# A change to a kernel

A Trainium2 kernel in Tile. Each change is traced through the code before it is run; then its result is given, and at the end why.

## The inputs

From the reference program:

~~~python
D_MODEL = 2048
BATCH = 1
SEQ = 256
DEPTH = 1
POOL_WINDOWS = (2, 4, 8, 16)
POOL_GROUPS = 4
POOL_WIDTH = D_MODEL // 2
POOL_GROUP_DIM = POOL_WIDTH // POOL_GROUPS
GLA_HEADS = 4
GLA_KEY_DIM = D_MODEL // 2
GLA_VALUE_DIM = D_MODEL
GLA_HEAD_K = GLA_KEY_DIM // GLA_HEADS
GLA_HEAD_V = GLA_VALUE_DIM // GLA_HEADS
GLA_GATE_RANK = 16
GLA_GATE_TAU = 16.0
GLA_CHUNK = 64
D_FF = -(-8 * D_MODEL // (3 * 256)) * 256
N_BRANCHES = 2
EPS = 1e-6
IN_SIZES = (POOL_WIDTH, GLA_KEY_DIM, GLA_KEY_DIM, GLA_VALUE_DIM, GLA_GATE_RANK, GLA_VALUE_DIM, N_BRANCHES * D_MODEL)
D_IN = sum(IN_SIZES)
DEPTH_2 = 2
MEM_TOKENS = 256
ROPE_THETA = 10000.0
Q_BLOCK = 128
MLA_HEADS = D_MODEL // 256
QK_NOPE_DIM = 128
QK_ROPE_DIM = 64
QK_HEAD_DIM = QK_NOPE_DIM + QK_ROPE_DIM
V_HEAD_DIM = 128
Q_LORA_RANK = D_MODEL // 4
KV_LORA_RANK = D_MODEL // 8
MLA_WIDTH = MLA_HEADS * V_HEAD_DIM
CONV_WIDTH = D_MODEL // 4
CONV_K = 3
MEM_HEADS = 4
MEM_HEAD_DIM = D_MODEL // 16
def setup_inputs(seed=0):
    out = dict(first_inputs(seed))
    for name, value in second_inputs(seed + 1).items():
        if name != "x":
            out[name + "_2"] = value
    return out
def setup_inputs(seed=0):
    import zlib
    import numpy as np
    out = dict(_drawn_inputs(seed))
    spreads = {}
    factors = {'b_branch_gates': 8.0,
     'q_norm_g_2': 8.0,
     'kv_norm_g_2': 8.0,
     'mem_norm_g_2': 8.0,
     'post_norm_g_2': 3.627}
    for name, (base, spread) in spreads.items():
        noise = np.random.default_rng([zlib.crc32(name.encode()), seed]).standard_normal(out[name].shape)
        drawn = base * np.exp(spread * noise) if base else spread * noise
        out[name] = __import__('jax').numpy.asarray(drawn.astype(out[name].dtype))
    for name, factor in factors.items():
        out[name] = (out[name] * factor).astype(out[name].dtype)
    return out
~~~

## The kernel

This version passes the check below. Parts that the changes do not touch are left out, as marked.

~~~python
from contextlib import ExitStack
import numpy as np
import concourse.bacc as bacc
import concourse.bass as bass
import concourse.tile as tile
from concourse import mybir
from concourse.bass_utils import run_bass_kernel_spmd
F32 = mybir.dt.float32
F32R = mybir.dt.float32r
I32 = mybir.dt.int32
U8 = mybir.dt.uint8
AF = mybir.ActivationFunctionType
ALU = mybir.AluOpType
AX = mybir.AxisListType
P = 128
T = 256
D = 2048
EPS = 1e-6
FF = 5632
FF_PARTS = ((0, 16), (16, 16), (32, 12))
LEVELS = (1, 2, 4, 8, 16, 32, 64)
MLA_SCALE = 192.0 ** -0.5
MEM_SCALE = 128.0 ** -0.5
LOOK = 3
SPLIT_BUFS = 5
RAW_BUFS = 3
SLOTS = 32
INV_FREQ = [float.fromhex(s) for s in (
    "0x1.0000000000000p+0 0x1.7ff2220000000p-1 0x1.1feb340000000p-1 0x1.afd1360000000p-2 "
    "0x1.43d1360000000p-2 0x1.e5a8460000000p-3 0x1.6c310e0000000p-3 0x1.111aee0000000p-3 "
    "0x1.99999a0000000p-4 0x1.33281a0000000p-4 0x1.ccab840000000p-5 0x1.59742a0000000p-5 "
    "0x1.030dc60000000p-5 0x1.84869e0000000p-6 0x1.235a720000000p-6 0x1.b4f7e40000000p-7 "
    "0x1.47ae140000000p-7 0x1.eb73600000000p-8 0x1.7089380000000p-8 0x1.145cee0000000p-8 "
    "0x1.9e7c700000000p-9 0x1.36d21a0000000p-9 0x1.d22a500000000p-10 0x1.5d931c0000000p-10 "
    "0x1.0624de0000000p-10 0x1.8929180000000p-11 0x1.26d42c0000000p-11 0x1.ba2e4a0000000p-12 "
    "0x1.4b96c00000000p-12 0x1.f1502a0000000p-13 0x1.74eea60000000p-13 0x1.17a8e40000000p-13"
).split()]
def two_pi_pieces(count):
    from fractions import Fraction
    two_pi = 2 * Fraction(31415926535897932384626433832795028841971693993751, 10 ** 49)
    out, rest = [], two_pi
    for _ in range(count):
# ... lines 43 to 54 left out
VECS = (
    [("mix_pre", 16), ("mix_post", 16), ("ffn_pre", 16), ("ffn_post", 16), ("b_gate", 8),
     ("pool_scale", 8), ("gla", 4), ("bg0", 16), ("bg1", 16)]
    + [(f"{n}{l}", w) for l in range(2) for n, w in
       (("pre", 16), ("post", 16), ("mem", 16), ("qn", 4), ("kvn", 2), ("cw0_", 4), ("cw1_", 4), ("cw2_", 4))]
)
VOFF = {}
# ... lines 62 to 65 left out
NVEC = _o
class Group:
    def __init__(self, name, kind, kt, width, n, host):
        self.name, self.kind, self.kt, self.width, self.n, self.host = name, kind, kt, width, n, host
        self.gk = min(4, kt)
        self.ng = kt // self.gk
def cols(w, spans):
    return np.concatenate([w[:, a:b] for a, b in spans], axis=1)
def plan():
    g = []
    win = lambda i: i["w_in"][0]
    gv = lambda i: np.concatenate([win(i)[:, 5120:5136], win(i)[:, 3072:5120]], axis=1)
    span = lambda o: (lambda i: [win(i)[:, o + 512 * c:o + 512 * c + 512] for c in range(4)])
    g.append(Group("p", "T", 16, 512, 2, lambda i: [win(i)[:, 512 * c:512 * c + 512] for c in range(2)]))
    g.append(Group("gv", "N", 16, 416, 4, lambda i: [gv(i)[:, 416 * c:416 * c + 416] for c in range(4)]))
    g.append(Group("gv4", "N", 16, 400, 1, lambda i: [gv(i)[:, 1664:2064]]))
    g.append(Group("wpool", "G", 4, 256, 2, lambda i: [
        np.concatenate([i["w_pool"][0, 2 * c], i["w_pool"][0, 2 * c + 1]], axis=0) for c in range(2)]))
    g.append(Group("qk", "T", 16, 512, 4, lambda i: [
        win(i)[:, o + 512 * c:o + 512 * c + 512] for c in range(2) for o in (2048, 1024)]))
    g.append(Group("bra", "T", 8, 512, 4, lambda i: [i["w_branch_a"][0][:, 512 * c:512 * c + 512] for c in range(4)]))
    g.append(Group("ga", "T", 16, 512, 4, span(7184)))
    g.append(Group("r", "T", 16, 512, 4, span(5136)))
    g.append(Group("brb", "T", 16, 512, 4, lambda i: [i["w_branch_b"][0][:, 512 * c:512 * c + 512] for c in range(4)]))
    g.append(Group("gb", "T", 16, 512, 4, span(9232)))
    g.append(Group("wout", "T", 16, 512, 4, lambda i: [i["w_out"][0][:, 512 * c:512 * c + 512] for c in range(4)]))
    mem = lambda n, l: (lambda i: [i[n][l]])
    g.append(Group("mk0", "T", 16, 512, 1, mem("w_mk_2", 0)))
    g.append(Group("mv0", "N", 16, 512, 1, mem("w_mv_2", 0)))
    for q, (t0, n) in enumerate(FF_PARTS):
        g.append(Group(f"fu{q}", "T", 16, 512, n // 2, lambda i, t0=t0, n=n: [
            np.concatenate([i["w_ffn_gate"][0][:, t * 128:t * 128 + 256], i["w_ffn_up"][0][:, t * 128:t * 128 + 256]], axis=1)
            for t in range(t0, t0 + n, 2)]))
        g.append(Group(f"fd{q}", "T", n, 512, 4, lambda i, t0=t0, n=n: [
            i["w_ffn_down"][0][t0 * 128:(t0 + n) * 128, 512 * c:512 * c + 512] for c in range(4)]))
    g.append(Group("mk1", "T", 16, 512, 1, mem("w_mk_2", 1)))
    for l in range(2):
        if l == 1:
            g.append(Group("mv1", "N", 16, 512, 1, mem("w_mv_2", 1)))
        w2 = lambda i, l=l: i["w_in_2"][l]
        uq = lambda i, l=l: i["w_uq_2"][l].reshape(512, 8, 192)
        ukv = lambda i, l=l: i["w_ukv_2"][l].reshape(256, 8, 256)
        g.append(Group(f"lat{l}", "N", 16, 416, 2, lambda i, f=w2: [f(i)[:, 0:416], f(i)[:, 416:832]]))
        g.append(Group(f"conv{l}", "T", 16, 512, 3, lambda i, f=w2: [f(i)[:, o:o + 512] for o in (1344, 1856, 832)]))
        g.append(Group(f"uqn{l}", "T", 4, 512, 2, lambda i, f=uq: [
            f(i)[:, 4 * c:4 * c + 4, :128].reshape(512, 512) for c in range(2)]))
        g.append(Group(f"uqr{l}", "N", 4, 512, 1, lambda i, f=uq: [f(i)[:, :, 128:].reshape(512, 512)]))
        g.append(Group(f"ukn{l}", "T", 2, 512, 2, lambda i, f=ukv: [
            f(i)[:, 4 * c:4 * c + 4, :128].reshape(256, 512) for c in range(2)]))
        g.append(Group(f"ukv{l}", "N", 2, 512, 2, lambda i, f=ukv: [
            f(i)[:, 4 * c:4 * c + 4, 128:].reshape(256, 512) for c in range(2)]))
        g.append(Group(f"qm{l}", "T", 16, 512, 1, lambda i, f=w2: [f(i)[:, 2368:2880]]))
        g.append(Group(f"gate{l}", "T", 16, 512, 4, lambda i, f=w2: [
            f(i)[:, 2880 + 512 * c:2880 + 512 * c + 512] for c in (2, 3, 0, 1)]))
        g.append(Group(f"wo{l}", "T", 16, 512, 4, lambda i, l=l: [
            i["w_o_2"][l][:, 512 * c:512 * c + 512] for c in range(4)]))
    return g
def pack(group, inputs):
    out = []
    for w in group.host(inputs):
        w = w.reshape(group.ng, group.gk, P, group.width)
        out.append(w.transpose(0, 2, 1, 3).reshape(group.ng, P, group.gk * group.width))
    return np.ascontiguousarray(np.concatenate(out, axis=0))
def host_arrays(inputs):
    f = {k: np.asarray(v) for k, v in inputs.items()}
    arrays = {"w_" + g.name: pack(g, f) for g in plan()}
    col = lambda v: v.reshape(-1, P).T
    src = {"mix_pre": f["norm_mix_pre"][0], "mix_post": f["norm_mix_post"][0], "ffn_pre": f["norm_ffn_pre"][0],
           "ffn_post": f["norm_ffn_post"][0], "b_gate": f["b_gate"][0], "pool_scale": f["pool_scale"][0],
           "gla": f["gla_norm"][0], "bg0": f["b_branch_gates"][0, 0], "bg1": f["b_branch_gates"][0, 1]}
    for l in range(2):
        src.update({f"pre{l}": f["pre_norm_g_2"][l], f"post{l}": f["post_norm_g_2"][l], f"mem{l}": f["mem_norm_g_2"][l],
                    f"qn{l}": f["q_norm_g_2"][l], f"kvn{l}": f["kv_norm_g_2"][l]})
        for j in range(3):
            src[f"cw{j}_{l}"] = f["conv_w_2"][l, j]
    arrays["vecs"] = np.ascontiguousarray(np.concatenate([col(src[n]) for n, _ in VECS], axis=1))
    fm = lambda a: np.ascontiguousarray(a[0].reshape(T, 4, 4, P).transpose(1, 3, 2, 0).reshape(4, P, 4 * T))
    arrays["xT"] = fm(f["x"])
    arrays["memT"] = fm(f["mem_2"])
    arrays["wgu"] = np.ascontiguousarray(f["w_gate_up"][0])
    arrays["pos"] = np.ascontiguousarray(f["positions_2"][0].reshape(2, P).T)
    arrays["c_ident"] = np.eye(P, dtype=np.float32)
    j, i = np.arange(P)[:, None], np.arange(P)[None, :]
    masks = [j == i]
# ... lines 150 to 158 left out
def strided(ap, offset, dims):
    return bass.AP(tensor=ap.tensor, offset=ap.offset + offset, ap=[list(ap.ap[0])] + [list(d) for d in dims])
class Act:
    def __init__(self, k, name, n):
        self.h = [k.newR(f"{name}h{s}") for s in range((n + 3) // 4)]
        self.l = [k.newR(f"{name}l{s}") for s in range((n + 3) // 4)]
        self.n = n
        self.ready = set()
    def hi(self, kt):
        return self.h[kt // 4][:, kt % 4, :]
    def lo(self, kt):
        return self.l[kt // 4][:, kt % 4, :]
class Kernel:
    def __init__(self, ctx, tc, ins, out, dbg=None):
        self.tc, self.nc, self.ins, self.out, self.dbg = tc, tc.nc, ins, out, dbg
        pool = lambda name, bufs, **kw: ctx.enter_context(tc.tile_pool(name=name, bufs=bufs, **kw))
# ... lines 175 to 183 left out
        self.S = {}
    def _n(self, name):
        self.uid += 1
        return f"{name}_{self.uid}"
    def newF(self, name):
        return self.slots.tile([P, 4 * T], F32, tag="slot", name=self._n(name))
    def newR(self, name):
        return self.slots.tile([P, 4, T], F32R, tag="slot", name=self._n(name))
    def aux(self, name="aux"):
        return self.pa.tile([P, 2, T], F32, tag="aux", name=self._n(name))
    def small(self, shape, tag, bufs=4, dt=F32):
        return self.sp.tile(shape, dt, tag=tag, bufs=bufs, name=self._n(tag))
    def vec(self, name, i):
        o = VOFF[name][0]
        return self.vecs[:, o + i:o + i + 1]
    def vecb(self, name, i, n):
        o = VOFF[name][0]
        return self.vecs[:, o + i:o + i + n].unsqueeze(2).to_broadcast([P, n, T])
    @staticmethod
    def f4(t):
        return t.rearrange("p (a t) -> p a t", t=T)
    @staticmethod
    def tok(ap, n):
        return ap.unsqueeze(1).to_broadcast([P, n, T])
    def show(self, name, ap):
        if self.dbg is not None:
            self.dbg(self.nc, name, ap)
    def start(self, gen):
        self.gens.append(gen)
    def advance(self):
        for g in list(self.gens):
            try:
                next(g)
            except StopIteration:
                self.gens.remove(g)
    def need(self, key):
        n = 0
        while key not in self.S:
            n += 1
            assert n < 10000, key
            self.advance()
        return self.S[key]
    def wait(self, key):
        while key not in self.S:
            yield
    def split(self, act, s, src, n=4, scale=1.0):
        nc = self.nc
        hi, lo = act.h[s][:, :n], act.l[s][:, :n]
        if scale == 1.0:
            nc.scalar.copy(hi, src)
            nc.vector.tensor_sub(lo, src, hi.bitcast(F32))
        else:
            nc.scalar.mul(hi, src, scale)
            nc.vector.scalar_tensor_tensor(lo, src, scale, hi.bitcast(F32), ALU.mult, ALU.subtract)
        act.ready.update(range(4 * s, 4 * s + n))
    def rstd(self, accs, dim, key):
        nc = self.nc
        ps = self.aux("st")
        pv = ps[:, 0, 0:2]
        for i in range(2):
            tiles = [self.f4(a)[:, g, i * P:(i + 1) * P] for a in accs for g in range(4)]
            for q, a in enumerate(tiles):
                nc.tensor.matmul(pv[:, i:i + 1], a, self.ones[:, 0:1],
                                 start=(i == 0 and q == 0), stop=(q == len(tiles) - 1), skip_group_check=True)
        ms = self.small([P, 2], "ms")
        nc.vector.tensor_scalar(ms, pv, 1.0 / dim, EPS, ALU.mult, ALU.add)
        rs = self.small([P, 2], "rs_" + key, 1)
        nc.gpsimd.tensor_tensor(rs, ms, self.mhalf, op=ALU.pow)
        dg = self.small([P, 2, P], "diag", 1)
        for i in range(2):
            nc.vector.tensor_scalar(dg[:, i], self.ident, rs[:, i:i + 1], None, ALU.mult)
        yield
        pb = self.aux("rb")
        nc.tensor.matmul(pb[:, 0], self.ones, dg.rearrange("p a b -> p (a b)"), start=True, stop=True)
        rb = self.small([P, T], "rb_" + key, 1)
        nc.scalar.copy(rb, pb[:, 0])
        return rs, rb
    def build_stream(self):
        self.subs = []
        self.granules = []
        for g in plan():
            for c in range(g.n):
                ch = {"g": g, "c": c, "ps": None, "started": set()}
                for q in range(g.ng):
# ... lines 268 to 273 left out
    def load(self, gi, parts=1):
        if gi >= len(self.granules):
            return
        gr = self.granules[gi]
        g = gr["g"]
        t = self.raw.tile([P, 4 * 512], F32, tag="raw", name=self._n("raw"))
        n = g.gk * g.width
        m = n // parts
        for q in range(parts):
            self.nc.sync.dma_start(t[:, q * m:(q + 1) * m], self.ins["w_" + g.name][gr["row"]][:, q * m:(q + 1) * m])
        gr["tile"] = t
    def do_split(self, i):
# ... lines 286 to 290 left out
        wh = self.spl.tile([P, 1024], F32R, tag="wh", name=self._n("wh"))
        wl = self.spl.tile([P, 1024], F32R, tag="wl", name=self._n("wl"))
# ... lines 293 to 297 left out
    def do_mm(self, i):
# ... lines 299 to 303 left out
        if ch["ps"] is None:
            ch["ps"] = self.pm.tile([P, 1024], F32, tag="pm", name=self._n("pm"))
# ... lines 306 to 342 left out
    def run(self):
        self.build_stream()
        self.constants()
        n = len(self.subs)
        self.begin()
        for i in range(n):
            if i + LOOK < n:
                self.do_split(i + LOOK)
            self.do_mm(i)
            self.advance()
        while self.gens:
            self.advance()
    def constants(self):
        nc, cp, ins = self.nc, self.cp, self.ins
        self.x = []
        self.vecs = cp.tile([P, NVEC], F32, name="vecs")
# ... lines 359 to 371 left out
        self.ident = cp.tile([P, P], F32, name="ident")
        nc.sync.dma_start(self.ident, ins["c_ident"])
        self.masks = cp.tile([P, (1 + len(LEVELS)) * P], U8, name="masks")
# ... lines 375 to 379 left out
        self.freq = cp.tile([P, 32], F32, name="freq")
        nc.sync.dma_start(self.freq, ins["c_freq"])
        self.pos = cp.tile([P, 2], I32, name="pos")
        nc.sync.dma_start(self.pos, ins["pos"])
        self.ones = cp.tile([P, P], F32, name="ones")
        nc.gpsimd.memset(self.ones, 1.0)
        self.mhalf = cp.tile([P, 2], F32, name="mhalf")
        nc.gpsimd.memset(self.mhalf, -0.5)
    def split_gain(self, act, kt, src, gain):
        nc = self.nc
        nc.scalar.mul(act.hi(kt), src, gain)
        nc.vector.scalar_tensor_tensor(act.lo(kt), src, gain, act.hi(kt).bitcast(F32), ALU.mult, ALU.subtract)
        act.ready.add(kt)
    def begin(self):
        nc, cp = self.nc, self.cp
        h = Act(self, "h", 16)
        self.S["h_b1"] = h
        def pair(q):
            for kt in (2 * q, 2 * q + 1):
                self.split_gain(h, kt, self.f4(self.x[kt // 4])[:, kt % 4], self.vec("mix_pre", kt))
# ... lines 400 to 402 left out
        def rest():
            for q in range(LOOK, 8):
                pair(q)
                yield
        self.start(rest())
        self.hbg = cp.tile([P, 32], F32, name="hbg")
        o = VOFF["bg0"][0]
        nc.vector.tensor_scalar(self.hbg, self.vecs[:, o:o + 32], 0.5, None, ALU.mult)
        self.hgla = cp.tile([P, 4], F32, name="hgla")
        o = VOFF["gla"][0]
        nc.vector.tensor_scalar(self.hgla, self.vecs[:, o:o + 4], 0.5, None, ALU.mult)
        self.start(self.stats_of(self.x, D, "b1", LOOK))
        self.start(self.rope_tables())
    def stats_of(self, slots, dim, key, delay=0):
        nc = self.nc
        acc = None
        for _ in range(delay):
            yield
        for s, t in enumerate(slots):
            sq = self.newF("sq")
            nc.scalar.activation(sq, t, AF.Square)
            if acc is None:
                acc = sq
            else:
                nc.vector.tensor_add(acc, acc, sq)
            yield
        rs, rb = yield from self.rstd([acc], dim, "h")
        self.S["rs_" + key], self.S["rb_" + key] = rs, rb
    def rope_tables(self):
        nc = self.nc
        for _ in range(8):
            yield
        pf = self.small([P, 2], "posf", 1)
        nc.vector.tensor_copy(pf, self.pos)
        ang = self.small([P, 2, 32], "ang", 1)
        nt = self.small([P, 2, 32], "angn", 1)
        for i in range(2):
            nc.vector.tensor_scalar(ang[:, i], self.freq, pf[:, i:i + 1], None, ALU.mult)
        magic = 12582912.0
        for e, count in ((24, 5), (12, 4), (0, 4)):
            unit = 2.0 ** e
            nc.vector.tensor_scalar(nt, ang, 1.0 / (2 * np.pi * unit), magic, ALU.mult, ALU.add)
            nc.vector.tensor_scalar(nt, nt, magic, None, ALU.subtract)
            for piece in two_pi_pieces(count):
                nc.vector.scalar_tensor_tensor(ang, nt, -piece * unit, ang, ALU.mult, ALU.add)
            yield
        nc.vector.tensor_scalar(ang, ang, 3.1415925, -3.1415925, ALU.min, ALU.max)
        sin = self.small([P, 2, 32], "sin", 1)
        cos = self.small([P, 2, 32], "cos", 1)
        nc.scalar.activation(nt, ang, AF.Abs)
        nc.scalar.activation(sin, ang, AF.Sin)
        nc.scalar.activation(cos, nt, AF.Sin, bias=float(np.pi / 2), scale=-1.0)
        self.S["rope"] = (sin, cos)
    def acts(self, name, c):
        base = name.rstrip("0123456789")
        if name in ("gv", "gv4", "p", "qk", "ga", "r", "gb"):
            return self.S["h_b1"]
        if name == "wpool":
            d = self.need(("d", c))
            return d
        if name == "bra":
            return self.S["pool"]
        if name == "brb":
            return self.S["og"]
        if name == "wout":
            return self.S["mix"]
        if base in ("mk", "mv"):
            return self.need(name[0] + "a" + name[2] + name[1])
        if base == "fu":
            return self.need("h_ffn")
        if base == "fd":
            return self.S["f" + name[2]]
        l = name[-1]
        if base in ("lat", "conv", "qm", "gate"):
            return self.need("h_l" + l)
        if base in ("uqn", "uqr"):
            return self.need("qlat" + l)
        if base in ("ukn", "ukv"):
            return self.need("kvlat" + l)
        if base == "wo":
            return self.S["y" + l]
        raise KeyError(name)
    def evac_gv(self, name, c, ps):
        nc = self.nc
        c = 4 if name == "gv4" else c
        w = 400 if c == 4 else 416
        rs = self.need("rs_b1")
        pv = ps.rearrange("p (i c) -> p i c", i=2)
        lo, hi = c * 416, c * 416 + w
        if c == 0:
            self.S["v"] = [None] * 4
            gl = self.small([P, 2, 16], "glr", 1)
            for i in range(2):
                nc.scalar.mul(gl[:, i], pv[:, i, 0:16], rs[:, i:i + 1])
            self.start(self.gate_rank(gl))
        for h in range(4):
            a, b = max(lo, 16 + 512 * h), min(hi, 16 + 512 * h + 512)
            if a >= b:
                continue
            if self.S["v"][h] is None:
                self.S["v"][h] = self.newF("v")
            v = self.S["v"][h].rearrange("p (i c) -> p i c", i=2)
            for i in range(2):
                nc.scalar.mul(v[:, i, a - 16 - 512 * h:b - 16 - 512 * h], pv[:, i, a - lo:b - lo], rs[:, i:i + 1])
    def gate_rank(self, gl):
        nc = self.nc
        yield
        ps = self.aux("glrT")
        for i in range(2):
            nc.tensor.transpose(ps[:16, 0, i * P:(i + 1) * P], gl[:, i], self.ident)
        yield
        gT = self.cp.tile([16, T], F32, name="glrT")
        nc.scalar.copy(gT, ps[:16, 0])
        self.S["glrT"] = gT
    def evac_p(self, name, c, ps):
        nc = self.nc
        p = self.newF("p")
        nc.vector.tensor_mul(self.f4(p), self.f4(ps), self.tok(self.need("rb_b1"), 4))
        self.start(self.pool_windows(c, p))
    def pool_windows(self, c, p):
        nc = self.nc
        p4 = self.f4(p)
        cnt = self.newF("count")
        nc.sync.dma_start(cnt, self.ins["c_count"][c])
        cur, step = p4, 1
        res = self.f4(self.newF("wina"))
        spare = self.f4(self.newF("winb"))
        n0 = 0
        bufs = [res, spare]
        finals = {}
        for w in (2, 4, 8, 16)[:2 * c + 2]:
            dst = bufs[0] if cur is not bufs[0] else bufs[1]
            nc.vector.tensor_add(dst[:, n0:, step:], cur[:, n0:, step:], cur[:, n0:, :T - step])
            nc.vector.tensor_copy(dst[:, n0:, :step], cur[:, n0:, :step])
            if w == (8 if c else 2):
                finals[0] = dst
                n0 = 2
            if w == (16 if c else 4):
                finals[1] = dst
            cur, step = dst, step * 2
            yield
        d = Act(self, "d", 4)
        for g in range(2):
            f = finals[g][:, 2 * g:2 * g + 2]
            nc.vector.tensor_mul(f, f, self.f4(cnt)[:, 2 * g:2 * g + 2])
            nc.vector.tensor_sub(f, f, p4[:, 2 * g:2 * g + 2])
        yield
        for g in range(2):
            f = finals[g][:, 2 * g:2 * g + 2]
            hi = d.h[0][:, 2 * g:2 * g + 2]
            nc.scalar.copy(hi, f)
            nc.vector.tensor_sub(d.l[0][:, 2 * g:2 * g + 2], f, hi.bitcast(F32))
        d.ready.update(range(4))
        self.S[("d", c)] = d
    def evac_wpool(self, name, c, ps):
        if c == 0:
            self.S["pool"] = Act(self, "pool", 8)
        a = self.S["pool"]
        for j in range(4):
            self.split_gain(a, 4 * c + j, self.f4(ps)[:, j], self.vec("pool_scale", 4 * c + j))
    def evac_qk(self, name, c, ps):
        nc = self.nc
        rb = self.need("rb_b1")
        pair = c // 2
        if c % 2 == 0:
            self.S[("kq", pair)] = None
            self.kq = [self.newF("kq").rearrange("p (q c t) -> p q c t", q=2, t=T) for _ in range(2)]
        for hh in range(2):
            src = self.f4(ps)[:, 2 * hh:2 * hh + 2]
            dst = self.kq[hh][:, c % 2]
            if c % 2 == 0:
                nc.vector.tensor_mul(dst, src, self.tok(rb, 2))
            else:
                nc.vector.scalar_tensor_tensor(dst, src, 0.0625, self.tok(rb, 2), ALU.mult, ALU.mult)
        if c % 2 == 1:
            self.start(self.gla_pair(pair, self.kq))
    def gla_pair(self, pair, kq):
        if pair:
            yield from self.wait(("o", 1))
        for hh in range(2):
            yield from self.gla_head(2 * pair + hh, kq[hh])
    def gla_head(self, h, kq):
        nc = self.nc
        gT = self.need("glrT")
        pu = self.aux("u")
        for c in range(2):
            nc.tensor.matmul(pu[:, c], self.wgu[:, (2 * h + c) * P:(2 * h + c + 1) * P], gT, start=(c == 0), stop=True,
                             skip_group_check=True)
        bf = self.newF("bf")
        bfv = bf.rearrange("p (q c t) -> p q c t", q=2, t=T)
        nc.gpsimd.memset(bfv[:, 0], 0.0)
        at = self.newF("at")
        nc.gpsimd.memset(at[:, :384], 0.0)
        yield
        e = self.newF("e")
        ev = self.f4(e)
        for c in range(2):
            b = self.vec("b_gate", 2 * h + c)
            nc.vector.tensor_scalar(bfv[:, 1, c], pu[:, c], b, 0.0, ALU.add, ALU.min)
            nc.scalar.activation(ev[:, c], pu[:, c], AF.Abs, bias=b)
        nc.scalar.activation(ev[:, 0:2], ev[:, 0:2], AF.Exp, scale=-1.0)
        nc.scalar.activation(ev[:, 0:2], ev[:, 0:2], AF.Ln, bias=1.0)
        yield
        nc.vector.tensor_sub(bfv[:, 1], bfv[:, 1], ev[:, 0:2])
        nlev = len(LEVELS) + 2
        W, PS = {}, {}
        def sel(ap, s, nb):
            return strided(ap, 0, [[2 * s, nb], [2 * T + s, 2], [1, s]])
        def prep(li):
            s = 1 << (li - 1)
            if li > 1:
                q = s // 2
                bv = strided(bf, 0, [[2 * q, T // q], [1, q]])
# ... lines 616 to 623 left out
            wv = strided(xw, 2 * T, [[2 * s, nb], [s, 2], [1, s]])
            nc.scalar.activation(xv, sel(bf, s, nb), AF.Exp, scale=1.0 / 16.0)
            nc.vector.tensor_mul(wv, xv, sel(kq, s, nb))
            W[li] = self.f4(xw)[:, 2:4]
        def products(li):
            ps = self.aux("lev")
            pv = ps.rearrange("p a t -> p (a t)").rearrange("p (a t) -> p a t", t=P)
            if li == nlev - 1:
                for c in range(2):
                    nc.tensor.matmul(pv[:, 0], W[li][:, c, :P], W[li][:, c, P:], start=(c == 0), stop=(c == 1))
            else:
                for i in range(2):
                    tk = slice(i * P, (i + 1) * P)
                    for c in range(2):
                        a = kq[:, 0, c, tk] if li == 0 else W[li][:, c, tk]
                        b = kq[:, 1, c, tk] if li == 0 else W[li][:, c, tk]
                        nc.tensor.matmul(pv[:, i], a, b, start=(i == 0 and c == 0), stop=(c == 1), skip_group_check=True)
            PS[li] = pv
            W.pop(li, None)
        atv = at[:, :384].rearrange("p (a t) -> p a t", t=P)
        def keep(li):
            pv = PS.pop(li)
            if li == nlev - 1:
                nc.vector.tensor_copy(atv[:, 1], pv[:, 0])
            else:
                m = self.masks[:, li * P:(li + 1) * P].unsqueeze(1).to_broadcast([P, 2, P])
                nc.vector.copy_predicated(strided(at, 0, [[2 * P, 2], [1, P]]), m, pv[:, 0:2])
        for st in range(nlev + 3):
            if 2 <= st < nlev + 2:
                products(st - 2)
            if 1 <= st < nlev:
                prep(st)
            if st >= 3:
                keep(st - 3)
            yield
        v = self.S["v"][h].rearrange("p (i c) -> p i c", i=2)
        o = self.newF("o")
        sq = self.newF("sq")
        o4, s4 = self.f4(o), self.f4(sq)
        for half in range(2):
            ps = self.aux("o")
            for a in range(2):
                vt = 2 * half + a
                nc.tensor.matmul(ps[:, a], v[:, 0, vt * P:(vt + 1) * P], at[:, 0:T], start=(a == 0), stop=False,
                                 skip_group_check=True)
                nc.tensor.matmul(ps[:, a, P:], v[:, 1, vt * P:(vt + 1) * P], at[:, T:T + P], start=False, stop=True,
                                 skip_group_check=True)
            yield
            nc.scalar.activation(s4[:, 2 * half:2 * half + 2], ps, AF.Square)
            g = self.hgla[:, 2 * half:2 * half + 2].unsqueeze(2).to_broadcast([P, 2, T])
            nc.vector.tensor_mul(o4[:, 2 * half:2 * half + 2], ps, g)
        yield
        _, rb = yield from self.rstd([sq], 512, "o")
        nc.vector.tensor_mul(o4, o4, self.tok(rb, 4))
        self.show(f"o{h}", o)
        self.S[("o", h)] = o
    def evac_bra(self, name, c, ps):
        if c == 0:
            self.S["ya"] = [None] * 4
        t = self.S["ya"][c] = self.newF("ya")
        self.nc.scalar.copy(t, ps)
    def evac_brb(self, name, c, ps):
        if c == 0:
            self.S["yb"] = [None] * 4
        t = self.S["yb"][c] = self.newF("yb")
        self.nc.scalar.copy(t, ps)
    def evac_r(self, name, c, ps):
# ... lines 691 to 694 left out
        nc.vector.tensor_mul(self.f4(z), self.f4(ps), self.tok(self.S["rb_b1"], 4))
        nc.scalar.activation(t, z, AF.Tanh, scale=0.5)
        yield
        nc.vector.scalar_tensor_tensor(t, t, 1.0, z, ALU.add, ALU.mult)
        yield from self.wait(("o", c))
        nc.vector.tensor_mul(t, t, self.S[("o", c)])
        yield
        self.split(self.S["og"], c, self.f4(t))
    def gate_tanh(self, c, ps, b):
        nc = self.nc
        z, t = self.newF("z"), self.newF("th")
        nc.vector.tensor_mul(self.f4(z), self.f4(ps), self.tok(self.S["rb_b1"], 4))
        for j in range(4):
            nc.scalar.activation(self.f4(t)[:, j], self.f4(z)[:, j], AF.Tanh, scale=0.5,
                                 bias=self.hbg[:, 16 * b + 4 * c + j:16 * b + 4 * c + j + 1])
        yield
        return t
    def evac_ga(self, name, c, ps):
        t = yield from self.gate_tanh(c, ps, 0)
        ya = self.S["ya"][c]
        self.nc.vector.scalar_tensor_tensor(ya, t, 1.0, ya, ALU.add, ALU.mult)
    def evac_gb(self, name, c, ps):
        nc = self.nc
        if c == 0:
            self.S["mix"] = Act(self, "mix", 16)
        t = yield from self.gate_tanh(c, ps, 1)
        nc.vector.scalar_tensor_tensor(t, t, 1.0, self.S["yb"][c], ALU.add, ALU.mult)
        yield
        nc.vector.tensor_add(t, t, self.S["ya"][c])
        yield
        self.split(self.S["mix"], c, self.f4(t), scale=0.5)
    def post(self, c, src, gain, nxt):
        nc = self.nc
        if c == 0:
            self.mg, self.acc = [], []
        sq = self.newF("sq")
        nc.scalar.activation(self.f4(sq), src, AF.Square)
# ... lines 732 to 734 left out
        if c in (1, 2):
            nc.vector.tensor_add(self.acc[0], self.acc[0], sq)
        else:
            self.acc.append(sq)
        if c == 3:
            self.start(self.finish_post(nxt))
    def finish_post(self, nxt):
        nc = self.nc
        mg, acc, x = self.mg, self.acc, self.x
        h = None
        if nxt:
            h = self.S["h_" + nxt[0]] = Act(self, "h", 16)
        yield
        _, rb = yield from self.rstd(acc, D, "post")
        if not nxt:
            for s in range(4):
                nc.vector.tensor_mul(self.f4(mg[s]), self.f4(mg[s]), self.tok(rb, 4))
                (nc.gpsimd if s in (0, 2) else nc.vector).tensor_add(x[s], x[s], mg[s])
                nc.sync.dma_start(self.out[s], x[s])
            return
        for st in range(6):
            if st < 4:
                nc.vector.tensor_mul(self.f4(mg[st]), self.f4(mg[st]), self.tok(rb, 4))
                nc.gpsimd.tensor_add(x[st], x[st], mg[st])
            if 1 <= st <= 4:
                self.gain_hi(h, st - 1, x[st - 1], nxt[1])
            if st >= 2:
                self.gain_lo(h, st - 2, x[st - 2], nxt[1])
            yield
        yield from self.stats_of(x, D, nxt[0])
    def gain_hi(self, act, s, src, gain):
        for j in range(4):
            self.nc.scalar.mul(act.hi(4 * s + j), self.f4(src)[:, j], self.vec(gain, 4 * s + j))
    def gain_lo(self, act, s, src, gain):
        for j in range(4):
            kt = 4 * s + j
            self.nc.vector.scalar_tensor_tensor(act.lo(kt), self.f4(src)[:, j], self.vec(gain, kt), act.hi(kt).bitcast(F32),
                                                ALU.mult, ALU.subtract)
            act.ready.add(kt)
    def load_x(self):
        self.x = [self.newF("x") for _ in range(4)]
        for s in range(4):
            self.nc.sync.dma_start(self.x[s], self.ins["xT"][s])
    def evac_wout(self, name, c, ps):
        if c == 0:
            self.load_x()
            self.start(self.mem_prep(0, "ma0k", "ma0v"))
        self.post(c, self.f4(ps), "mix_post", ("ffn", "ffn_pre"))
# ... lines 783 to 785 left out
        def fetch():
            s = len(raw)
            if s < 4:
                raw.append(self.newF("mem"))
                nc.sync.dma_start(raw[s], self.ins["memT"][s])
        fetch()
        fetch()
        for _ in range(4):
# ... lines 794 to 797 left out
        acc = None
# ... lines 799 to 817 left out
    def evac_mk(self, name, c, ps):
        t = self.newF("mk")
        self.nc.vector.tensor_mul(self.f4(t), self.f4(ps), self.tok(self.need("rb_mem"), 4))
        self.S[name] = self.f4(t)
        self.S.pop("ma" + name[2] + "k")
    def evac_mv(self, name, c, ps):
        rs = self.need("rs_mem")
        t = self.newF("mv")
        for i in range(2):
            self.nc.scalar.mul(t[:, 512 * i:512 * i + 512], ps[:, 512 * i:512 * i + 512], rs[:, i:i + 1])
        self.S[name] = t.rearrange("p (i c) -> p i c", i=2)
        self.S.pop("ma" + name[2] + "v")
    def evac_fu(self, name, c, ps):
        nc = self.nc
        part = int(name[2])
# ... lines 833 to 850 left out
    def evac_fd(self, name, c, ps):
        nc = self.nc
        part = int(name[2])
        if part == 0:
            if c == 0:
                self.S["dA"] = [None] * 4
# ... lines 857 to 860 left out
        nc.vector.tensor_add(t, t, ps)
        if part == 2:
            if c == 0:
                self.S.pop("f0", None)
                self.S.pop("f1", None)
                self.start(self.mem_prep(1, "ma1k"))
            self.post(c, self.f4(t), "ffn_post", ("l0", "pre0"))
    def evac_lat(self, name, c, ps):
        nc = self.nc
        l = name[-1]
        rs = self.need("rs_l" + l)
        if c == 0:
            self.ql = self.newF("ql").rearrange("p (i c) -> p i c", i=2)
            self.kl = self.newF("kl").rearrange("p (i c) -> p i c", i=2)
        for i in range(2):
            if c == 0:
                nc.scalar.mul(self.ql[:, i, 0:416], ps[:, 512 * i:512 * i + 416], rs[:, i:i + 1])
            else:
                nc.scalar.mul(self.ql[:, i, 416:512], ps[:, 512 * i:512 * i + 96], rs[:, i:i + 1])
                nc.scalar.mul(self.kl[:, i, 0:320], ps[:, 512 * i + 96:512 * i + 416], rs[:, i:i + 1])
        if c == 1:
            self.start(self.lat_norm(l, self.ql, self.kl))
            self.start(self.rope_k(l, self.kl))
    def lat_norm(self, l, ql, kl):
# ... lines 885 to 912 left out
        self.S["qlat" + l], self.S["kvlat" + l] = qa, ka
    def rotate(self, dst, src, tmp, n):
        nc = self.nc
        sin, cos = self.need("rope")
# ... lines 917 to 928 left out
        for _ in range(8):
# ... lines 930 to 969 left out
    def evac_uqn(self, name, c, ps):
        l = name[-1]
        if c == 0:
            self.S["qT" + l] = [None, None]
        t = self.S["qT" + l][c] = self.newF("qT")
        self.nc.scalar.copy(t, ps)
    def evac_ukn(self, name, c, ps):
        l = name[-1]
        if c == 0:
            self.S["kT" + l] = [None, None]
        t = self.S["kT" + l][c] = self.newF("kT")
        self.nc.scalar.copy(t, ps)
    def evac_uqr(self, name, c, ps):
        l = name[-1]
        q = self.newF("qr")
        tmp = self.newF("qrt")
        v = lambda t: t.rearrange("p (i h d) -> p i h d", i=2, d=64)
        self.rotate(v(q), v(ps), v(tmp), 8)
        self.start(self.rope_qT(l, q))
    def rope_qT(self, l, q):
        nc = self.nc
        yield
        yield
        r = self.newF("qrT")
        for a in range(2):
            ps = self.aux("qrT")
            for b in range(2):
                for i in range(2):
                    o = 512 * i + (2 * a + b) * P
                    nc.tensor.transpose(ps[:, b, i * P:(i + 1) * P], q[:, o:o + P], self.ident)
            yield
            nc.scalar.copy(self.f4(r)[:, 2 * a:2 * a + 2], ps)
        self.S["qrT" + l] = self.f4(r)
    def evac_ukv(self, name, c, ps):
        nc = self.nc
        l = name[-1]
        if c == 0:
            self.S["vN" + l] = [None, None]
        t = self.S["vN" + l][c] = self.newF("vN")
        nc.scalar.copy(t, ps)
        if c == 1:
            self.start(self.mla(l))
    def softmax_pv(self, ps, scale, v, out):
        nc = self.nc
        mx = self.small([P, 2], "mx")
        nc.vector.reduce_max(mx, ps, axis=AX.X)
        nc.vector.tensor_scalar(mx, mx, -scale, None, ALU.mult)
        pp = self.newF("prob")
        p4 = self.f4(pp)
# ... lines 1019 to 1037 left out
        nc.scalar.copy(out, po[:, 0])
    def staggered(self, gens, gap):
        active, n = [], 0
        pending = list(gens)
        while active or pending:
            if pending and n % gap == 0:
                active.append(pending.pop(0))
            n += 1
            for g in list(active):
                try:
                    next(g)
                except StopIteration:
                    active.remove(g)
            yield
    def mla(self, l):
        for key in ("qrT", "krT", "rope"):
            yield from self.wait(key + l if key != "rope" else key)
        yield from self.staggered([self.mla_head(l, h) for h in range(8)], 2)
        self.S["aout" + l] = [self.f4(t) for t in self.S["qT" + l]]
    def mla_head(self, l, h):
# ... lines 1058 to 1063 left out
        for i in range(2):
            tk = slice(i * P, (i + 1) * P)
            nc.tensor.matmul(ps[:, i], q[:, tk], k, start=(i == 0), stop=False, skip_group_check=True)
            nc.tensor.matmul(ps[:, i], qr[b:b + 64, h // 2, tk], kr[b:b + 64, :], start=False, stop=True,
                             skip_group_check=True)
        yield
        vn = self.S["vN" + l][h // 4].rearrange("p (i c) -> p i c", i=2)
        v = [vn[:, i, (h % 4) * P:(h % 4 + 1) * P] for i in range(2)]
        yield from self.softmax_pv(ps, MLA_SCALE, v, q)
    def evac_qm(self, name, c, ps):
        l = name[-1]
        t = self.newF("qm")
        self.nc.vector.tensor_mul(self.f4(t), self.f4(ps), self.tok(self.S["rb_l" + l], 4))
        self.start(self.memory(l, self.f4(t)))
    def memory(self, l, qm):
        yield from self.staggered([self.memory_head(l, h, qm[:, h]) for h in range(4)], 2)
        self.S["mixed3" + l] = qm
    def memory_head(self, l, h, q):
        nc = self.nc
        k = self.S["mk" + l][:, h]
        ps = self.aux("sc")
        for i in range(2):
            nc.tensor.matmul(ps[:, i], q[:, i * P:(i + 1) * P], k, start=(i == 0), stop=True, skip_group_check=True)
        yield
        v = [self.S["mv" + l][:, i, h * P:(h + 1) * P] for i in range(2)]
        yield from self.softmax_pv(ps, MEM_SCALE, v, q)
    def evac_gate(self, name, c, ps):
        nc = self.nc
        l = name[-1]
        part = (2, 3, 0, 1)[c]
        if c == 0:
            self.S["y" + l] = Act(self, "y", 16)
        z, t = self.newF("z"), self.newF("th")
        nc.vector.tensor_mul(self.f4(z), self.f4(ps), self.tok(self.S["rb_l" + l], 4))
        nc.scalar.activation(t, z, AF.Tanh, scale=0.5)
        yield
        nc.vector.scalar_tensor_tensor(t, t, 1.0, z, ALU.add, ALU.mult)
        key = ("aout", "aout", "mixed2", "mixed3")[part] + l
        yield from self.wait(key)
        src = self.S[key][part] if part < 2 else self.f4(self.S[key]) if part == 2 else self.S[key]
        yield
        nc.vector.tensor_mul(self.f4(t), self.f4(t), src)
        yield
        self.split(self.S["y" + l], part, self.f4(t), scale=0.5)
    def evac_wo(self, name, c, ps):
        l = name[-1]
        if c == 0 and l == "0":
            self.start(self.mem_prep(1, "ma1v"))
        self.post(c, self.f4(ps), "post" + l, ("l1", "pre1") if l == "0" else None)
def build(tc, ins, out, dbg=None):
    with ExitStack() as ctx:
        k = Kernel(ctx, tc, ins, out, dbg)
        with tc.manual_schedule():
            k.run()
def kernel(**inputs):
    arrays = host_arrays(inputs)
    nc = bacc.Bacc("TRN2", target_bir_lowering=False, num_devices=1)
    ins = {n: nc.dram_tensor(n, a.shape, mybir.dt.from_np(a.dtype), kind="ExternalInput").ap() for n, a in arrays.items()}
    out = nc.dram_tensor("outT", (4, P, 4 * T), F32, kind="ExternalOutput").ap()
    with tile.TileContext(nc) as tc:
        build(tc, ins, out)
    r = run_bass_kernel_spmd(nc, [arrays], core_ids=[0])
    y = r.results[0]["outT"]
    return np.ascontiguousarray(y.reshape(4, P, 4, T).transpose(3, 0, 2, 1).reshape(1, T, D))
~~~

## The check

Each version is built for the chip and then run in the instruction-level simulator with its race detector on. The run must end, and the outputs must be finite and agree with the reference within bounds. A version can fail by a data race, a semaphore race, a deadlock, NaN or inf, wrong values, a read of memory that it has not written, or a refusal by the build. The simulator fills memory that was never written with NaN and refuses most reads of bytes that still belong to an earlier tile. Tile gives a tile its slot at its first write; tiles of one tag take their slots in the order in which the code first writes them, while other ready work may be reordered; a deadlock over slots is found when the kernel is built.

## Change 1, to the kernel above

~~~diff
--- before.py
+++ after.py
@@ -21,7 +21,9 @@
 LEVELS = (1, 2, 4, 8, 16, 32, 64)
 MLA_SCALE = 192.0 ** -0.5
 MEM_SCALE = 128.0 ** -0.5
+GATE_ORDER = (2, 3, 0, 1)
 LOOK = 3
+GLA_GAP = 26
 SPLIT_BUFS = 5
 RAW_BUFS = 3
 SLOTS = 32
@@ -76,13 +78,15 @@
     win = lambda i: i["w_in"][0]
     gv = lambda i: np.concatenate([win(i)[:, 5120:5136], win(i)[:, 3072:5120]], axis=1)
     span = lambda o: (lambda i: [win(i)[:, o + 512 * c:o + 512 * c + 512] for c in range(4)])
+    g.append(Group("gv", "N", 16, 416, 1, lambda i: [gv(i)[:, :416]]))
+    qk = lambda pair: (lambda i: [win(i)[:, o + 512 * pair:o + 512 * pair + 512] for o in (2048, 1024)])
+    g.append(Group("qk0", "T", 16, 512, 2, qk(0)))
+    g.append(Group("gv1", "N", 16, 416, 3, lambda i: [gv(i)[:, 416 * c:416 * c + 416] for c in (1, 2, 3)]))
+    g.append(Group("gv4", "N", 16, 400, 1, lambda i: [gv(i)[:, 1664:2064]]))
+    g.append(Group("qk1", "T", 16, 512, 2, qk(1)))
     g.append(Group("p", "T", 16, 512, 2, lambda i: [win(i)[:, 512 * c:512 * c + 512] for c in range(2)]))
-    g.append(Group("gv", "N", 16, 416, 4, lambda i: [gv(i)[:, 416 * c:416 * c + 416] for c in range(4)]))
-    g.append(Group("gv4", "N", 16, 400, 1, lambda i: [gv(i)[:, 1664:2064]]))
     g.append(Group("wpool", "G", 4, 256, 2, lambda i: [
         np.concatenate([i["w_pool"][0, 2 * c], i["w_pool"][0, 2 * c + 1]], axis=0) for c in range(2)]))
-    g.append(Group("qk", "T", 16, 512, 4, lambda i: [
-        win(i)[:, o + 512 * c:o + 512 * c + 512] for c in range(2) for o in (2048, 1024)]))
     g.append(Group("bra", "T", 8, 512, 4, lambda i: [i["w_branch_a"][0][:, 512 * c:512 * c + 512] for c in range(4)]))
     g.append(Group("ga", "T", 16, 512, 4, span(7184)))
     g.append(Group("r", "T", 16, 512, 4, span(5136)))
@@ -116,9 +120,10 @@
             f(i)[:, 4 * c:4 * c + 4, 128:].reshape(256, 512) for c in range(2)]))
         g.append(Group(f"qm{l}", "T", 16, 512, 1, lambda i, f=w2: [f(i)[:, 2368:2880]]))
         g.append(Group(f"gate{l}", "T", 16, 512, 4, lambda i, f=w2: [
-            f(i)[:, 2880 + 512 * c:2880 + 512 * c + 512] for c in (2, 3, 0, 1)]))
-        g.append(Group(f"wo{l}", "T", 16, 512, 4, lambda i, l=l: [
-            i["w_o_2"][l][:, 512 * c:512 * c + 512] for c in range(4)]))
+            f(i)[:, 2880 + 512 * c:2880 + 512 * c + 512] for c in GATE_ORDER]))
+        rows = lambda w: np.concatenate([w[512 * q:512 * q + 512] for q in GATE_ORDER], axis=0)
+        g.append(Group(f"wo{l}", "T", 16, 512, 4, lambda i, l=l, rows=rows: [
+            rows(i["w_o_2"][l][:, 512 * c:512 * c + 512]) for c in range(4)]))
     return g
 def pack(group, inputs):
     out = []
@@ -236,7 +241,7 @@
             nc.scalar.mul(hi, src, scale)
             nc.vector.scalar_tensor_tensor(lo, src, scale, hi.bitcast(F32), ALU.mult, ALU.subtract)
         act.ready.update(range(4 * s, 4 * s + n))
-    def rstd(self, accs, dim, key):
+    def rstd(self, accs, dim, key, urgent=False):
         nc = self.nc
         ps = self.aux("st")
         pv = ps[:, 0, 0:2]
@@ -253,8 +258,12 @@
         for i in range(2):
             nc.vector.tensor_scalar(dg[:, i], self.ident, rs[:, i:i + 1], None, ALU.mult)
         yield
+        if not urgent:
+            yield
         pb = self.aux("rb")
         nc.tensor.matmul(pb[:, 0], self.ones, dg.rearrange("p a b -> p (a b)"), start=True, stop=True)
+        if urgent:
+            return rs, pb[:, 0]
         rb = self.small([P, T], "rb_" + key, 1)
         nc.scalar.copy(rb, pb[:, 0])
         return rs, rb
@@ -426,6 +435,7 @@
             else:
                 nc.vector.tensor_add(acc, acc, sq)
             yield
+        yield
         rs, rb = yield from self.rstd([acc], dim, "h")
         self.S["rs_" + key], self.S["rb_" + key] = rs, rb
     def rope_tables(self):
@@ -455,7 +465,7 @@
         self.S["rope"] = (sin, cos)
     def acts(self, name, c):
         base = name.rstrip("0123456789")
-        if name in ("gv", "gv4", "p", "qk", "ga", "r", "gb"):
+        if name in ("gv", "gv1", "gv4", "p", "qk0", "qk1", "ga", "r", "gb"):
             return self.S["h_b1"]
         if name == "wpool":
             d = self.need(("d", c))
@@ -484,9 +494,10 @@
         raise KeyError(name)
     def evac_gv(self, name, c, ps):
         nc = self.nc
-        c = 4 if name == "gv4" else c
+        c += {"gv": 0, "gv1": 1, "gv4": 4}[name]
         w = 400 if c == 4 else 416
-        rs = self.need("rs_b1")
+        yield from self.wait("rs_b1")
+        rs = self.S["rs_b1"]
         pv = ps.rearrange("p (i c) -> p i c", i=2)
         lo, hi = c * 416, c * 416 + w
         if c == 0:
@@ -504,6 +515,8 @@
             v = self.S["v"][h].rearrange("p (i c) -> p i c", i=2)
             for i in range(2):
                 nc.scalar.mul(v[:, i, a - 16 - 512 * h:b - 16 - 512 * h], pv[:, i, a - lo:b - lo], rs[:, i:i + 1])
+            if b == 16 + 512 * h + 512:
+                self.S[("v", h)] = True
     def gate_rank(self, gl):
         nc = self.nc
         yield
@@ -516,6 +529,7 @@
         self.S["glrT"] = gT
     def evac_p(self, name, c, ps):
         nc = self.nc
+        yield from self.wait("rb_b1")
         p = self.newF("p")
         nc.vector.tensor_mul(self.f4(p), self.f4(ps), self.tok(self.need("rb_b1"), 4))
         self.start(self.pool_windows(c, p))
@@ -562,25 +576,28 @@
             self.split_gain(a, 4 * c + j, self.f4(ps)[:, j], self.vec("pool_scale", 4 * c + j))
     def evac_qk(self, name, c, ps):
         nc = self.nc
-        rb = self.need("rb_b1")
-        pair = c // 2
-        if c % 2 == 0:
-            self.S[("kq", pair)] = None
-            self.kq = [self.newF("kq").rearrange("p (q c t) -> p q c t", q=2, t=T) for _ in range(2)]
+        yield from self.wait("rb_b1")
+        rb = self.S["rb_b1"]
+        pair = int(name[2])
+        if c == 0:
+            self.S["kq"] = self.S.get("kq", []) + [self.newF("kq").rearrange("p (q c t) -> p q c t", q=2, t=T) for _ in range(2)]
         for hh in range(2):
             src = self.f4(ps)[:, 2 * hh:2 * hh + 2]
-            dst = self.kq[hh][:, c % 2]
-            if c % 2 == 0:
+            dst = self.S["kq"][2 * pair + hh][:, c]
+            if c == 0:
                 nc.vector.tensor_mul(dst, src, self.tok(rb, 2))
             else:
                 nc.vector.scalar_tensor_tensor(dst, src, 0.0625, self.tok(rb, 2), ALU.mult, ALU.mult)
-        if c % 2 == 1:
-            self.start(self.gla_pair(pair, self.kq))
-    def gla_pair(self, pair, kq):
-        if pair:
-            yield from self.wait(("o", 1))
-        for hh in range(2):
-            yield from self.gla_head(2 * pair + hh, kq[hh])
+        if c == 1:
+            self.S[f"kq{pair}"] = True
+            if pair == 0:
+                self.start(self.gla())
+    def gla(self):
+        def head(h):
+            yield from self.wait(f"kq{h // 2}")
+            yield from self.gla_head(h, self.S["kq"][h])
+        yield from self.wait("glrT")
+        yield from self.staggered([head(h) for h in range(4)], GLA_GAP)
     def gla_head(self, h, kq):
         nc = self.nc
         gT = self.need("glrT")
@@ -594,16 +611,15 @@
         at = self.newF("at")
         nc.gpsimd.memset(at[:, :384], 0.0)
         yield
-        e = self.newF("e")
-        ev = self.f4(e)
+        ev = self.f4(at)[:, 2:4]
         for c in range(2):
             b = self.vec("b_gate", 2 * h + c)
             nc.vector.tensor_scalar(bfv[:, 1, c], pu[:, c], b, 0.0, ALU.add, ALU.min)
             nc.scalar.activation(ev[:, c], pu[:, c], AF.Abs, bias=b)
-        nc.scalar.activation(ev[:, 0:2], ev[:, 0:2], AF.Exp, scale=-1.0)
-        nc.scalar.activation(ev[:, 0:2], ev[:, 0:2], AF.Ln, bias=1.0)
-        yield
-        nc.vector.tensor_sub(bfv[:, 1], bfv[:, 1], ev[:, 0:2])
+        nc.scalar.activation(ev, ev, AF.Exp, scale=-1.0)
+        nc.scalar.activation(ev, ev, AF.Ln, bias=1.0)
+        yield
+        nc.vector.tensor_sub(bfv[:, 1], bfv[:, 1], ev)
         nlev = len(LEVELS) + 2
         W, PS = {}, {}
         def sel(ap, s, nb):
@@ -656,6 +672,9 @@
             if st >= 3:
                 keep(st - 3)
             yield
+            if 1 <= st < nlev:
+                yield
+        yield from self.wait(("v", h))
         v = self.S["v"][h].rearrange("p (i c) -> p i c", i=2)
         o = self.newF("o")
         sq = self.newF("sq")
@@ -745,7 +764,7 @@
         if nxt:
             h = self.S["h_" + nxt[0]] = Act(self, "h", 16)
         yield
-        _, rb = yield from self.rstd(acc, D, "post")
+        _, rb = yield from self.rstd(acc, D, "post", True)
         if not nxt:
             for s in range(4):
                 nc.vector.tensor_mul(self.f4(mg[s]), self.f4(mg[s]), self.tok(rb, 4))
@@ -868,7 +887,8 @@
     def evac_lat(self, name, c, ps):
         nc = self.nc
         l = name[-1]
-        rs = self.need("rs_l" + l)
+        yield from self.wait("rs_l" + l)
+        rs = self.S["rs_l" + l]
         if c == 0:
             self.ql = self.newF("ql").rearrange("p (i c) -> p i c", i=2)
             self.kl = self.newF("kl").rearrange("p (i c) -> p i c", i=2)
@@ -988,8 +1008,8 @@
         self.start(self.rope_qT(l, q))
     def rope_qT(self, l, q):
         nc = self.nc
-        yield
-        yield
+        for _ in range(4):
+            yield
         r = self.newF("qrT")
         for a in range(2):
             ps = self.aux("qrT")
@@ -1090,7 +1110,7 @@
     def evac_gate(self, name, c, ps):
         nc = self.nc
         l = name[-1]
-        part = (2, 3, 0, 1)[c]
+        part = GATE_ORDER[c]
         if c == 0:
             self.S["y" + l] = Act(self, "y", 16)
         z, t = self.newF("z"), self.newF("th")
@@ -1104,7 +1124,7 @@
         yield
         nc.vector.tensor_mul(self.f4(t), self.f4(t), src)
         yield
-        self.split(self.S["y" + l], part, self.f4(t), scale=0.5)
+        self.split(self.S["y" + l], c, self.f4(t), scale=0.5)
     def evac_wo(self, name, c, ps):
         l = name[-1]
         if c == 0 and l == "0":
~~~

### Trace

1. Hunks in the diff's order.
- Constants: `GATE_ORDER` and `GLA_GAP = 26` are added.
- `plan`: `gv` is cut to 1 chunk; `qk0`, `gv1` (3 chunks), `gv4` and `qk1` follow; `p` moves after them. The `wo` rows are permuted by `GATE_ORDER`.
- `rstd`: one more `yield`, or, with `urgent`, a returned PSUM slice of an `aux` tile.
- `stats_of`: one more `yield`. `acts`: new names.
- `evac_gv`, `evac_p`, `evac_qk`, `evac_lat` become generators that wait on keys; `("v", h)` keys appear.
- `gla_pair` becomes `gla` with staggered heads. `gla_head` drops slot `e` for the upper half of `at`, gains yields and a wait on `("v", h)`.
- `finish_post` is urgent. `rope_qT` waits 4 steps. `evac_gate` splits into slot `c`.

2. Weight columns. `gv(i)` has 16+2048 = 2064 columns. Chunks give 0..416, then 416..832, 832..1248, 1248..1664, then 1664..2064: complete. `c += {"gv": 0, "gv1": 1, "gv4": 4}[name]` gives 0, then 1, 2, 3, then 4, matching `lo = c * 416`.
   `qk(pair)` takes offset 2048 first and 1024 second, so c=0 is k and c=1 is q with 0.0625, as in the old nested comprehension. `pair` is bound by the call, not by a loop variable. `pack` is generic in `ng`, `gk` and `width`.

3. Output projection. Does y slot c meet the right rows? For c=0, part 2 is written into `act.h[0]`, kt 0..3. The `wo` rows begin with `w[1024:1536]`, the rows of part 2. For c=2, part 0 goes to kt 8..11 and the third block of rows is `w[0:512]`. The sum over the 2048 rows is only reordered. `rows` is a default argument, and every y slot is still written once.

4. Dispatch. `do_mm` is partly left out. The existing `name == "gv4"` test inside `evac_gv` shows that digits were already stripped, and `evac_ga` and `evac_bra` show that both generators and plain functions are accepted. `acts` names all three new groups (`qk0`, `gv1`, `qk1`) in its first test.

5. Could a generator call `need` on a missing key and re-enter itself through `advance`? `evac_p` calls `self.need("rb_b1")` only after `yield from self.wait("rb_b1")`. `gla_head` calls `self.need("glrT")`, but `gla` has already passed `self.wait("glrT")`. Both return at once.

6. PSUM held by waiting evacuations. With a [P,1024] split tile, two kts fit per sub, so a chunk of 16 kts takes 8 subs. `stats_of(..., LOOK)`: advances 1–3 are the delay, 4–7 the four slots, 8 the new yield, 9 the first half of `rstd`, 10 its new yield, 11 sets `rs_b1`. Chunk 0 ends with sub 8 (counted from 1), so its `pm` tile waits about three steps while `qk0` fills a second; that one ends with sub 16. No third is asked for first. The same count for `evac_lat`: the first quarter of h is ready at st=2, the statistics finish about nine steps after st=4, and chunk 1 ends with the 16th sub of `lat`, the eight subs of `mk1` or `mv1` coming before it. c=0 is queued before c=1, so `self.ql` exists when c=1 writes it.

7. `("v", h)` keys. The ends are 528, 1040, 1552 and 2064. h=0 ends in c=1 (416..832), h=1 in c=2, h=2 in c=3, h=3 in c=4 (`hi` = 2064). In c=3, h=3 has b=1664, so no early key is set. Each key is set after both `nc.scalar.mul` writes. `S["v"]` is created by c=0, which finishes before `gv1` ends.

8. Head timing, subs counted from 0. `gv` 0–7, `qk0` 8–23, `gv1` 24–47, `gv4` 48–55, `qk1` 56–71, `p` 72–87. Head 0 starts at about 24, head 1 at 50, head 2 at 76, head 3 at 102. A head takes 2 steps, then 12 stages with 8 extra yields, then the output: v is needed at step 23, the end is step 28. Head 0 needs v0 at 46 (ready at 31); head 1 needs v1 at 72; head 2 needs `kq1` at 76 (ready at 71). `S["kq"]` is extended by two tiles per pair, so index `2*pair+hh` is right. No head stalls, and their `rstd` calls lie 26 steps apart, so the single `diag` and `rb_o` are not contested.

9. `at` in place of `e`. `self.f4(at)[:, 2:4]` is columns 512..1023; the memset and the masks use 0..383. ScalarE writes both c halves before `Exp` reads them, and the subtraction comes next. The left-out lines of `prep` could name `e`; what is printed around them uses `bf`, `xw` and `kq` only.

10. Slots, 32 of them. The densest new moment is near sub 88: h 8, v 2, kq 2, o 2, head about 4 (`bf`, `at`, two level tiles, since `products` pops before `prep` adds), pool windows 4, d1 2, first half of `pool` 2. That makes about 26. Later: h 8, o 4, ya 4, og 8 and a few gate tiles, as before. No shortage follows from this. Inside the layers only the `qr` tile lives two steps longer; that total cannot be formed from the printed lines.

11. `bra` now directly follows `wpool`, and `acts` reads `self.S["pool"]` unguarded. `evac_wpool` c=0 creates it, and all of `wpool` precedes the first sub of `bra`. `wpool` c=1 uses `need(("d", 1))` at top level, which advances `pool_windows` until the key exists.

12. The urgent result. `pb[:, 0]` is [P,256] fp32 in PSUM. Its readers are `nc.vector.tensor_mul(mg, mg, tok(rb, 4))`, with one PSUM input beside an SBUF one, which the Trainium skill's PSUM page permits (at most one PSUM tensor input per VectorE instruction). GpSimd only adds `x[st]` and `mg[st]`, both SBUF. The bank stays live for four steps; `mem_prep` may use `aux` meanwhile, but an `st` tile is read in the step that writes it. No chain of waits back to `pb` results.

13. `diag` with the longer gap: could a second `rstd` take it between the write and `pb`? `mem_prep` starts at c=0 of `wout`, `fd2` or `wo0`, well before c=3 starts `finish_post`, whose urgent path has no added gap. `lat_norm` is left out; it runs after `rs_l` exists, hence after `stats_of`.

14. Weighing: tables, indices, keys and lifetimes agree. The riskiest new access is VectorE's reading of `pb[:, 0]` over four steps, closed by the `tensor_mul` lines having only that one PSUM operand and by the tracked `aux` tile. What remains is slot or `aux` pressure in left-out parts. The forecast is a pass.

Verdict before the run: it passes the check (chance of passing: 80 in 100).

### Result

The version passed the check.

## Why change 1 passed

A near version read memory that it had not written, or went out of bounds:

~~~text
RuntimeError: Attempt to read data for sbuf tensor v_69_455 (id: 79) accessed memory that's partially uninitialized
~~~

From that version to this one (the hunks that bear on the fault; 2 others are left out):

~~~diff
--- before.py
+++ after.py
@@ -80,9 +80,10 @@
     span = lambda o: (lambda i: [win(i)[:, o + 512 * c:o + 512 * c + 512] for c in range(4)])
     g.append(Group("gv", "N", 16, 416, 1, lambda i: [gv(i)[:, :416]]))
-    g.append(Group("qk", "T", 16, 512, 4, lambda i: [
-        win(i)[:, o + 512 * c:o + 512 * c + 512] for c in range(2) for o in (2048, 1024)]))
-    g.append(Group("p", "T", 16, 512, 2, lambda i: [win(i)[:, 512 * c:512 * c + 512] for c in range(2)]))
+    qk = lambda pair: (lambda i: [win(i)[:, o + 512 * pair:o + 512 * pair + 512] for o in (2048, 1024)])
+    g.append(Group("qk0", "T", 16, 512, 2, qk(0)))
     g.append(Group("gv1", "N", 16, 416, 3, lambda i: [gv(i)[:, 416 * c:416 * c + 416] for c in (1, 2, 3)]))
     g.append(Group("gv4", "N", 16, 400, 1, lambda i: [gv(i)[:, 1664:2064]]))
+    g.append(Group("qk1", "T", 16, 512, 2, qk(1)))
+    g.append(Group("p", "T", 16, 512, 2, lambda i: [win(i)[:, 512 * c:512 * c + 512] for c in range(2)]))
     g.append(Group("wpool", "G", 4, 256, 2, lambda i: [
         np.concatenate([i["w_pool"][0, 2 * c], i["w_pool"][0, 2 * c + 1]], axis=0) for c in range(2)]))
@@ -515,4 +516,6 @@
             for i in range(2):
                 nc.scalar.mul(v[:, i, a - 16 - 512 * h:b - 16 - 512 * h], pv[:, i, a - lo:b - lo], rs[:, i:i + 1])
+            if b == 16 + 512 * h + 512:
+                self.S[("v", h)] = True
     def gate_rank(self, gl):
         nc = self.nc
@@ -672,4 +675,5 @@
             if 1 <= st < nlev:
                 yield
+        yield from self.wait(("v", h))
         v = self.S["v"][h].rearrange("p (i c) -> p i c", i=2)
         o = self.newF("o")
~~~

The place most open to breakage is the read of `self.S["v"][h]` in `gla_head`. One `v` tile is filled by several `gv` chunks: c=0 writes only columns 0 to 399 of `v[0]`, because 16 of its 416 columns are gate rank, and c=1 writes 400 to 511. The key `("v", h)` is set only when `b == 16 + 512 * h + 512`, after both `nc.scalar.mul` writes, and `yield from self.wait(("v", h))` stands before the matmuls.

The near version ran all four `qk` chunks and `p` before `gv1`, and had no such wait. With eight subs per chunk, c=1 ends at sub 63, while head 0 emits its v matmuls near sub 46, if that version's `evac_qk`, which is not printed, starts it after the second `qk` chunk, near sub 24, as here. Its `vt=3` slice, columns 384 to 511, then holds 112 unwritten columns. That fits "partially uninitialized" on `v_69_455`; the message does not name the head, so `v[0]` is likely.

Here `gv1` follows `qk0`, so `v[0]` is whole at sub 31. By this count the new order alone suffices and the wait returns at once; either protection alone is not run. The deciding rule comes from the code and the message: a read traced before its write has no writer to depend on.

On a chip. No chip run of this version is shown, and a pass in the simulator leaves that open.

The trace in hindsight. The forecast was right. Steps 7 and 8 decided it: the keys fall in c=1, 2, 3 and 4, and head 0 reads v at 46 against a tile ready at 31. The recount agrees: 2 steps, 12 stages, 8 extra yields, so v at step 23 and the end at 28. No step that decides the result proved false. Step 10 names only `qr` as living longer inside the layers, but the new `yield` before `rstd` in `stats_of` also holds the `acc` slot one step longer. Step 14 ranked the `pb[:, 0]` read as riskiest, although the near run broke at v. Steps 6 and 8 rest on eight subs per chunk, which left-out `build_stream` fixes; steps 9, 10 and 13 lean on left-out `prep`, slot use and `mem_prep`. The pass settles the open doubt over slot and `aux` pressure.

To carry over. When weight groups are reordered under generators that are advanced step by step, compare the step at which each tile's last partial write is emitted with the step of its first read, and check that a key set after that last write guards the read.
